# A change to a kernel

A Trainium2 kernel in raw Bass. Each change is traced through the code before it is run; then its result is given, and at the end why.

## The inputs

From the reference program:

~~~python
D_MODEL = 2048
BATCH = 1
SEQ = 256
DEPTH = 1
N_Q_HEADS = 16
N_KV_HEADS = 4
Q_GROUP = N_Q_HEADS // N_KV_HEADS
HEAD_DIM = 128
WINDOW = 128
BLOCK = 128
ATTN_WIDTH = N_Q_HEADS * HEAD_DIM
KV_WIDTH = N_KV_HEADS * HEAD_DIM
SSM_WIDTH = D_MODEL // 2
SSM_GROUP = 16
SSM_GROUPS = SSM_WIDTH // SSM_GROUP
SSM_STATE = 64
DT_MIN = 1e-3
DT_MAX = 1e-1
PEER_HEADS = 8
N_KEYS = 128
N_EXPERTS = N_KEYS * N_KEYS
PEER_QDIM = 256
PEER_HALF = PEER_QDIM // 2
PEER_TOPK = 16
PEER_TOKEN_BLOCK = 128
RMS_EPS = 1e-6
IN_WIDTH = ATTN_WIDTH + 2 * KV_WIDTH + SSM_WIDTH + 2 * D_MODEL
IN_SPLITS = (ATTN_WIDTH, ATTN_WIDTH + KV_WIDTH, ATTN_WIDTH + 2 * KV_WIDTH,
             ATTN_WIDTH + 2 * KV_WIDTH + SSM_WIDTH,
             ATTN_WIDTH + 2 * KV_WIDTH + SSM_WIDTH + D_MODEL)
DEPTH_2 = 2
GRID_W = 64
CTX_LEN = 256
Q_BLOCK = 128
ROPE_THETA = 10000.0
EPS = 1e-6
ALPHA = (2 * DEPTH_2) ** 0.25
BETA = (8 * DEPTH_2) ** -0.25
N_EVEN = (DEPTH_2 + 1) // 2
N_ODD = DEPTH_2 // 2
def setup_inputs(seed=0):
    out = dict(first_inputs(seed))
    for name, value in second_inputs(seed + 1).items():
        if name != "x":
            out[name + "_2"] = value
    return out
def setup_inputs(seed=0):
    import zlib
    import numpy as np
    out = dict(_drawn_inputs(seed))
    spreads = {}
    factors = {'mix_norm_g': 4.524,
     'q_norm_g': 8.0,
     'k_norm_g': 8.0,
     'attn_sink': 5.251,
     'ssm_a_re': 8.0,
     'ssm_b_re': 3.213,
     'ssm_b_im': 3.174,
     'ssm_c_re': 3.206,
     'ssm_c_im': 3.2,
     'ffn_norm_g': 3.051,
     'ctx_2': 8.0,
     'c_ctx_2': 4.546,
     'b_mod_2': 8.0,
     'a_q_norm_2': 8.0,
     'a_w_qb_2': 8.0,
     'a_kv_norm_2': 8.0,
     'a_w_kvb_2': 4.862,
     'c_w_in_2': 3.08,
     'c_q_norm_2': 8.0,
     'c_k_norm_2': 8.0,
     'c_w_out_2': 2.977}
    for name, (base, spread) in spreads.items():
        noise = np.random.default_rng([zlib.crc32(name.encode()), seed]).standard_normal(out[name].shape)
        drawn = base * np.exp(spread * noise) if base else spread * noise
        out[name] = __import__('jax').numpy.asarray(drawn.astype(out[name].dtype))
    for name, factor in factors.items():
        out[name] = (out[name] * factor).astype(out[name].dtype)
    return out
~~~

## The kernel

This version passes the check below. Parts that the changes do not touch are left out, as marked.

~~~python
from contextlib import ExitStack
import concourse.bass as bass
from concourse import mybir
import numpy as np
F32 = mybir.dt.float32
F32R = mybir.dt.float32r
U32 = mybir.dt.uint32
ALU = mybir.AluOpType
ACT = mybir.ActivationFunctionType
AX = mybir.AxisListType.X
P = 128
T = 256
D = 2048
KC = D // P
# ... lines 15 to 32 left out
D_, M_ = True, False
SLOTS = [(D_, M_, M_), (M_, M_), (D_, M_), (D_, M_), (M_, M_), (D_, M_), (D_, M_), (M_, M_)]
MIXED = {"mix": [t for slot in SLOTS for t in slot]}
MIX = len(MIXED["mix"])
UNITS = 64
G0, N0, A0 = {}, {}, {}
# ... lines 39 to 59 left out
CONST = {}
# ... lines 61 to 68 left out
class Tile:
    def __init__(self, phase, j, i=None, per=0, dper=None, acc=1, skip=0):
        self.i, self.gs = i, per
        self.ns = per if dper is None else dper
        g0 = G0[phase] + j + skip
        self.slot, self.g0 = g0 % RING, g0
        pat = MIXED.get(phase, [True])
        jd = sum(pat[t % len(pat)] for t in range(j + skip))
        self.n0 = N0[phase] + jd
        self.par = self.n0 % 2
        self.a0 = A0[phase] + (4 * jd if phase.startswith("mla") else jd)
    def loaded(self):
        return at(16 * (self.g0 // RING + 1), self.i, 16 * self.gs // RING)
    def done(self):
        return at(self.g0 + 1, self.i, self.gs)
    def bank(self):
        return self.a0 % 4
    def bank_free(self):
        return at(self.a0 // 4 + 1, self.i, self.ns // 4)
    def next(self):
        t = Tile.__new__(Tile)
        t.i, t.gs, t.ns, t.n0 = self.i, self.gs, self.ns, self.n0 + 1
        t.g0 = DENSE_AT[t.n0] if t.n0 < NDENSE else None
        t.slot = t.g0 % RING if t.g0 is not None else None
        t.par = t.n0 % 2
        return t
# ... lines 95 to 121 left out
def build(nc, stream, vecs, consts, x_in, ctx_in, ssm_b, ssm_c, subkeys, out):
    es = ExitStack()
    with es:
        base = (nc.sbuf_base + 31) // 32 * 32
        top = nc.sbuf_usable_end
        mem = {}
        def place(name, shape, dt, off):
            n = int(np.prod(shape[1:])) * 4
            assert base + off + n <= top, (name, off + n, top - base)
            mem[name] = nc.alloc_sbuf_tensor_at(name, shape, dt, offset=base + off)
            return mem[name]
        K = 1024
# ... lines 134 to 141 left out
        Dd = (base + o + 1792 + 768 + 191) // 256 * 256 + 64 - base
        X = place("X", [P, KC, T], F32, Dd)
        h_hi = place("h_hi", [P, KC, T], F32R, Dd + 16 * K)
# ... lines 145 to 148 left out
        TA = Dd + 112 * K
        sq = place("sq", [P, 2, 4, T], F32, TA)
        rs = place("rs", [P, 2, T], F32, TA + 8 * K)
        ht = place("ht", [P, KC, T], F32, Dd + 80 * K)
        sq5 = place("sq5", [P, 5, T], F32, TA)
        rq5 = place("rq5", [P, 5, T], F32, TA + 5 * K)
        sco = place("sco", [P, 2, T], F32, TA + 11 * K)
        prt = place("prt", [P, 2, T], F32, TA + 13 * K)
# ... lines 157 to 159 left out
        s5w = place("s5w", [P, 14, 64], F32, TA + 10 * K)
        b_st = place("b_st", [P, 2, 2, 2, P], F32, Dd + 4 * K)
        c_out = place("c_out", [P, 2, 8, 3, 32], F32, Dd + 8 * K)
        c_st = place("c_st", [P, 2, 8, 32], F32, Dd + 14 * K)
        rot = place("rot", [P, 3, 2, 16, 16], F32, Dd + 80 * K)
# ... lines 165 to 171 stand in the diff
        _nd = CONST["nd"][0]
        rt = cst[:, _nd:_nd + 512].rearrange("p (a b c) -> p a b c", a=2, b=16)
# ... lines 174 to 181 left out
        kt = place("kt", [P, 3, T], F32, TA)
        ix = place("ix", [P, 2, 3, P], F32, TA + 3 * K)
        sv = place("sv", [P, 2, PH, TOPK], F32, TA + 6 * K)
        qs = place("qs", [P, 4, T], F32, TA + 7 * K)
        tv = place("tv", [P, 2, 16, TOPK], F32, TA + 11 * K)
        ti = place("ti", [P, 2, 16, TOPK], F32, TA + 13 * K)
        vv = place("vv", [P, 4, 2, TOPK], F32, TA + 15 * K)
        ii = place("ii", [P, 4, 2, TOPK], U32, TA + 15 * K + 512)
        mt = place("mt", [P, P], F32, TA + 16 * K)
        cand = place("cand", [P, TOPK, TOPK], F32, TA + 7 * K)
        cand2 = place("cand2", [P, TOPK, TOPK], F32, TA + 8 * K)
        eq = place("eq", [P, 2, TOPK, TOPK], F32, TA + 9 * K)
        oh2 = place("oh2", [P, 2, 8, P], F32, TA + 3 * K)
        oh1 = place("oh1", [P, 2, 8, HE], F32, TA + 11 * K)
        wp_hi = place("wp_hi", [P, 2, T], F32R, TA + 3 * K)
        wp_lo = place("wp_lo", [P, 2, T], F32R, TA + 5 * K)
# ... lines 198 to 228 left out
        q1 = place("q1", [P, HEADS, T], F32, Dd + 112 * K)
        csp = place("csp", [P, KC, 32], F32, Dd)
# ... lines 231 to 237 stand in the diff
            return xt(7 * (n % 2) + part)
        SQ, ROOT, REC, NRM, ROT_A, ROT_B = range(6)
# ... lines 240 to 250 left out
        def C(name, a=0, b=None):
            s, n = CONST[name]
            return cst[:, s + a:s + (n if b is None else b)]
        banks = es.enter_context(nc.psum_tensor("banks", [P, 8, 512], F32))
        def bank(b, n=512, a=0):
            return banks[:, b, a:a + n]
        sems = {}
        def S(name):
            if name not in sems:
                sems[name] = es.enter_context(nc.semaphore(name))
            return sems[name]
# ... lines 262 to 264 left out
        acc_free = [S(f"acc_free{b}") for b in range(4)]
        HALF = BLK // 2
        def hi_split(act, t):
            if t.g0 is None:
                return
            act.wait_ge(tile_loaded[t.slot], t.loaded())
            if t.n0 >= 2:
                act.wait_ge(mm_done, at(DENSE_AT[t.n0 - 2] + 1, t.i, t.gs))
            for h in range(2):
                s = slice(h * HALF, (h + 1) * HALF)
                act.copy(w_hi[:, t.par, s], ring[:, t.slot, s]).then_inc(hi_done, 1)
        def lo_split(eng, t, h):
            if t.g0 is None:
                return
            eng.wait_ge(hi_done, at(2 * t.n0 + 2 - h, t.i, 2 * t.ns))
# ... lines 280 to 282 left out
        def wait_weights(pe, t):
            for h in range(2):
                pe.wait_ge(lo_done[h], at(t.n0 + 1, t.i, t.ns))
        def dense(pe, t, xh, xl, n=T, b=None, before={}):
            if b is None:
                b = t.bank()
                pe.wait_ge(acc_free[b], t.bank_free())
            pe.wait_ge(lo_done[1], at(t.n0 + 1, t.i, t.ns))
            for k in range(BLK):
                if k in before:
                    before[k]()
                if k == HALF:
                    pe.wait_ge(lo_done[0], at(t.n0 + 1, t.i, t.ns))
                for w, x in ((w_hi, xh), (w_lo, xh), (w_hi, xl)):
                    m = pe.matmul(bank(b, n), w[:, t.par, k], x(k), start=(k == 0 and w is w_hi and x is xh),
                                  stop=(k == BLK - 1 and x is xl))
            m.then_inc(mm_done, 1)
        def xh1(k): return h_hi[:, k]
        def xl1(k): return h_lo[:, k]
        def xm_hi(k): return m_hi[:, k]
        def xm_lo(k): return m_lo[:, k]
        def mix_at(v, n):
            return sum(len(slot) for slot in SLOTS[:v]) + n
        def dense_slot(c0, v):
            return Tile("mix", MIX * c0 + mix_at(v, 0))
        block = es.enter_context(nc.Block())
        @block.sync
        def _(sp):
            for q in range(2):
                sp.dma_start(X[:, 8 * q:8 * q + 8], x_in[:, 8 * q:8 * q + 8]).then_inc(S(f"x_in{q}"), 16)
# ... lines 313 to 322 left out
        def _(act):
            chain = Sig(act, S("act_chain"))
            act.dma_start(vec[:], vecs).then_inc(S("in_ready"), 16)
# ... lines 326 to 336 stand in the diff
            sqrt_table()
            for q in range(4):
# ... lines 339 to 345 stand in the diff
            def split_hi(src, dst, ready, done, n=4, w=4, b0=0):
                for q in range(n):
# ... lines 348 to 355 stand in the diff
                act.wait_ge(S("phs_ready"), c0 + 1)
                act.activation(tab[c0 % 2][:], ph[:, 0:2], ACT.Sin, scale=TURN).then_inc(S("tab_ready"), 1)
            for j in range(8):
                hi_split(act, Tile("u", j).next())
                if j == 0:
                    act.activation(cs[:], V("cvec", 0, 32).rearrange("p (k s) -> p k s", s=2), ACT.Silu)\
                        .then_inc(S("cs_ready"), 1)
                    act.activation(s5w[:, 0], V("ssm_ls", 0, 64), ACT.Exp).then_inc(S("s5_act"), 1)
# ... lines 364 to 369 left out
            for j in range(4):
                hi_split(act, Tile("v", j).next())
            def mod_out(b):
                act.wait_ge(mm_done, Tile("mix", MIX * (b // 3) + mix_at((1, 4, 7)[b % 3], 1)).done())
# ... lines 374 to 377 left out
            def mix_out(c0, v):
                t = dense_slot(c0, v)
                d = 5 * c0 + (0, 2, 3, 5, 6).index(v)
                act.wait_ge(mm_done, t.done())
                if d < 20:
                    m = act.copy(qku[:, d], bank(d % 2, T))
                else:
                    m = act.activation(gates[:, d - 8], bank(d % 2, T), ACT.Sigmoid)
                m.then_inc(S("mix_read"), 1)
            def gelu(c0):
                act.wait_ge(S("y_ready"), c0 + 1)
                act.activation(qku[:, 20 + c0], us2[:], ACT.Gelu).then_inc(S("gelu_done"), 1)
            for c0 in range(8):
                if c0 < 7:
# ... lines 392 to 394 left out
                    act.dma_start(c_st[:], ssm_c[c0 + 1]).then_inc(S("c_loaded"), 16)
                if c0:
                    mod_back(3 * c0 - 1)
# ... lines 398 to 423 stand in the diff
                act.activation(sq5[:, 0], qku[:, 16 + g], ACT.Square)
                act.activation(sq5[:, 1:5], qku[:, 4 * g:4 * g + 4], ACT.Square).then_inc(S("sq5_ready"), 1)
            def roots(g):
                act.wait_ge(S("norm5_done"), g + 1)
                if g:
                    act.wait_ge(S("qk_ready"), g)
                act.activation(rq5[:, 1:5], banks[:, 4:6, :].rearrange("p a (b t) -> p (a b) t", t=T),
                               ACT.Sqrt, bias=V("eps"), scale=1.0 / P)
                act.activation(rq5[:, 0], bank(6, T), ACT.Sqrt, bias=V("eps"), scale=1.0 / P)\
                    .then_inc(S("root5"), 1)
            squares(0)
# ... lines 435 to 441 stand in the diff
                            .then_inc(S("ya_hi_done"), 1)
                act.wait_ge(mm_done, t.done())
                act.activation(gates[:, j], bank(t.bank(), T), ACT.Sigmoid).then_inc(acc_free[t.bank()], 1)
                if j % 2 == 1 and j < 8:
                    roots(j // 2)
                    if j < 7:
                        squares(j // 2 + 1)
            def o_hi(q):
                act.wait_ge(S("o_ready"), 4 * q + 4)
                act.copy(h_hi[:, 4 * q:4 * q + 4], qku[:, 4 * q:4 * q + 4]).then_inc(S("o_hi_done"), 1)
            for h in range(HEADS):
# ... lines 453 to 458 left out
                hi_split(act, t.next())
# ... lines 460 to 468 left out
                if h in (5, 9, 13):
# ... lines 470 to 476 stand in the diff
                act.copy(m_hi[:, j], gates[:, j]).then_inc(S("m_hi_done"), 1)
            def wout_square(j):
# ... lines 479 to 485 stand in the diff
                if j:
# ... lines 487 to 489 left out
            wout_square(KC - 1)
# ... lines 491 to 497 stand in the diff
                act.wait_ge(mm_done, t.done())
# ... lines 499 to 504 left out
            def up_act(half):
                with act.Fori(0, 16, 1) as i:
                    for j in range(4):
                        hi_split(act, Tile(f"up{half}", j, i, 4).next())
            with act.Fori(0, SELECT, 1) as i:
                for j in range(4):
                    t = Tile("down0", j, i, 4)
                    hi_split(act, t.next())
# ... lines 513 to 515 left out
            with act.Fori(0, 16 - SELECT, 1) as i:
                for j in range(4):
                    t = Tile("down0", j, i, 4, skip=4 * SELECT)
                    hi_split(act, t.next())
# ... lines 520 to 522 left out
            with act.Fori(0, 16, 1) as i:
                for j in range(4):
                    t = Tile("down1", j, i, 4)
                    hi_split(act, t.next())
# ... lines 527 to 530 left out
            act.dma_start(x_save, X[:]).then_inc(S("x_saved"), 16)
# ... lines 532 to 537 left out
            for j in range(9):
                hi_split(act, Tile("lat", j).next())
            act.wait_ge(S("lat_read"), 9)
            for k in range(8):
                if k >= 2:
                    act.wait_ge(S("lsum_done"), k - 1)
                act.activation(lsq[:, k % 2], lat[:, k], ACT.Square).then_inc(S("lsq_ready"), 1)
# ... lines 545 to 549 left out
            with act.Fori(0, 8, 1) as i:
                tb, tc, tu, tg = (Tile("conv", j, i, 4) for j in range(4))
                hi_split(act, tb.next())
                hi_split(act, tc.next())
# ... lines 554 to 556 left out
                hi_split(act, tu.next())
                hi_split(act, tg.next())
# ... lines 559 to 568 left out
            for hh in range(2):
                for j in range(4 - hh):
# ... lines 571 to 575 left out
                    if j in (0, 3):
                        if j == 3:
                            act.wait_ge(S("ll_done"), 4)
                        for m in range(4):
                            dst = qn if j == 0 else qr
# ... lines 581 to 598 left out
            def act_out(name, layer, n):
# ... lines 600 to 619 left out
                for q in range(4):
# ... lines 621 to 623 left out
                    act.activation(lns[:, q % 2, :, 0:n], XX[:, 4 * q:4 * q + 4, 0:n], ACT.Square)\
# ... lines 625 to 630 left out
            def k_head_act(j):
                t = Tile("k1", j)
                act.wait_ge(acc_free[t.bank()], t.a0 // 4 + 2)
                act.activation(xt(0, 2), k1[:, j].rearrange("p (a t) -> p a t", a=2), ACT.Square)\
# ... lines 635 to 638 left out
            for j in range(4):
                hi_split(act, Tile("k1", j).next())
            for j in range(4):
                hi_split(act, Tile("v1", j).next())
                k_head_act(j)
            def q_square(h):
# ... lines 645 to 648 left out
                act.activation(head_slot(h, SQ), bank(t.bank(), T), ACT.Square).then_inc(S("qsq_ready"), 1)
# ... lines 650 to 653 left out
            for h in range(HEADS):
                hi_split(act, Tile("q1", h).next())
# ... lines 656 to 667 left out
            hi_split(act, Tile("attn1", 0).next())
            gate_silu(0)
            for h in range(HEADS):
# ... lines 671 to 674 left out
                if h + 1 < HEADS:
                    hi_split(act, Tile("attn1", h + 1).next())
# ... lines 677 to 683 left out
        @block.gpsimd
        def _(pool):
# ... lines 686 to 692 stand in the diff
            norm_lo(0)
            for j in range(8):
# ... lines 695 to 697 left out
            def rotation(u):
# ... lines 699 to 702 left out
                A_ = lambda a: a.unsqueeze(2).to_broadcast([P, 16, 16])
                B_ = lambda a: a.unsqueeze(1).to_broadcast([P, 16, 16])
                if u >= 3:
                    pool.wait_ge(S("pq_ready"), u - 2)
                for f, (p0, p1, p2, p3, op) in enumerate(((ca, cb, sa, sb_, ALU.subtract),
# ... lines 708 to 717 left out
            for u in range(UNITS):
                c0, v = u // 8, u % 8
                if v in (1, 2, 4, 5, 7):
                    lo_split(pool, dense_slot(c0, (0, 0, 2, 3, 3, 5, 6, 6)[v]).next(), 0)
                if u + 3 < UNITS:
                    rotation(u + 3)
            for j in range(12):
                lo_split(pool, Tile("gate", j).next(), 0)
# ... lines 726 to 736 left out
            pool.wait_ge(lo_done[1], N0["down0"] + 1)
# ... lines 738 to 744 left out
            def gates_pool(half):
# ... lines 746 to 749 left out
                with pool.Fori(0, 16, 1) as i:
                    for j in range(2):
                        b0 = lambda n: at(2 * 16 * half + j + n, i, 2)
                        ts = bass.ds(i * 16 + 8 * j, 8)
                        gt = kt[:, 2, ts].unsqueeze(2).to_broadcast([P, 8, HE])
                        pool.wait_ge(S("oh1_eq"), b0(1))
# ... lines 756 to 786 left out
        def _(dve):
# ... lines 788 to 809 left out
            def gains():
# ... lines 811 to 822 left out
                L(dve.tensor_tensor(W(11), W(9), are, ALU.mult))
                L(dve.tensor_tensor(W(12), W(8), aim, ALU.mult))
# ... lines 825 to 840 stand in the diff
                dve.wait_ge(S(f"x_in{q}"), 16)
            norm_apply(0, "mix_g")
            norm_lo(0)
            TABV = V("tab", 0, 32)
            def cols(a, c0):
                return a[:, 8 * c0:8 * c0 + 8].unsqueeze(2).to_broadcast([P, 8, 32])
            def phases_dve(c0):
                if c0:
                    dve.wait_ge(S("tab_ready"), c0)
                tb = TABV.unsqueeze(1).to_broadcast([P, 8, 32])
# ... lines 851 to 864 left out
            def coeffs_dve(c0):
                dve.wait_ge(S("c_loaded"), 16 * (c0 + 1))
                dve.wait_ge(S("tab_ready"), c0 + 1)
                if c0 >= 2:
                    dve.wait_ge(S("out_done"), 8 * (c0 - 1))
                kr, ki = cols(s5_kr, c0), cols(s5_ki, c0)
                co = c_out[:, c0 % 2]
# ... lines 872 to 879 left out
            for j in range(8):
# ... lines 881 to 883 left out
                dve.tensor_scalar(qku[:, 20 + j], bank(t.bank(), T), 1.0, None, ALU.mult)\
                    .then_inc(acc_free[t.bank()], 1)
# ... lines 886 to 892 stand in the diff
                if j == 3:
# ... lines 894 to 908 left out
                dve.sem_inc(acc_free[Tile("v", 2 + tt).bank()], 1)
# ... lines 910 to 916 stand in the diff
                dve.wait_ge(S("bu_done"), u + 1)
                src = turned(u, bank(4 + u % 2).rearrange("p (f t) -> p f t", f=2))
                dve.tensor_tensor(td[:], src, r[:, 0:1].to_broadcast([P, 2, T]), ALU.mult)
                if u:
                    dve.wait_ge(S("scanned"), u)
                dve.tensor_tensor(crossed, src, r[:, 1:2].to_broadcast([P, 2, T]), ALU.mult).then_inc(S("bu_free"), 1)
# ... lines 923 to 926 left out
            def scan(u):
                dve.wait_ge(S("td_ready"), u + 1)
                dec = s5_r[:, u:u + 1].to_broadcast([P, T])
                for z in range(2):
                    m = dve.tensor_tensor_scan(scanned[:, z], dec, crossed[:, 1 - z], 0.0, ALU.mult, ALU.add)
                m.then_inc(S("scanned"), 1)
# ... lines 933 to 942 stand in the diff
                dve.wait_ge(S("out_done"), 8 * c0 + 8)
                if c0:
                    dve.wait_ge(S("gelu_done"), c0)
                dve.scalar_tensor_tensor(us2[:], qku[:, 20 + c0], V("ssm_d", c0), bank(6, T), ALU.mult, ALU.add)\
                    .then_inc(S("y_ready"), 1)
            for b in (2, 3):
                dve.wait_ge(acc_free[b], A0["gate"] // 4 + 1)
            demod(0)
            mix_add(0)
            for u in range(UNITS):
                c0, v = u // 8, u % 8
                scan(u)
                if v == 1 and c0:
                    y_sum(c0 - 1)
                if u + 1 < UNITS:
                    demod(u + 1)
                remod(u)
                if u + 1 < UNITS:
                    mix_add(u + 1)
                if v in (1, 2, 4, 5, 7):
                    lo_split(dve, dense_slot(c0, (0, 0, 2, 3, 3, 5, 6, 6)[v]).next(), 1)
                if v == 3 and c0 < 7:
# ... lines 965 to 971 stand in the diff
                dve.scalar_tensor_tensor(qku[:, 16 + g], qku[:, 16 + g], V("kg"), rq5[:, 0], ALU.mult, ALU.mult)
                q = qku[:, 4 * g:4 * g + 4]
                dve.scalar_tensor_tensor(q, q, small[:, 0:1], rq5[:, 1:5], ALU.mult, ALU.mult)\
                    .then_inc(S("qk_ready"), 1)
# ... lines 976 to 981 stand in the diff
                                          ya_hi[:, 4 * q:4 * q + 4].bitcast(F32), ALU.subtract)\
# ... lines 983 to 985 left out
                if j == 10:
                    dve.wait_ge(S("mod_read"), 24)
# ... lines 988 to 994 stand in the diff
            def o_lo(q):
                dve.wait_ge(S("o_hi_done"), q + 1)
                s = slice(4 * q, 4 * q + 4)
                dve.tensor_tensor(h_lo[:, s], qku[:, s], h_hi[:, s].bitcast(F32), ALU.subtract)\
                    .then_inc(S("o_lo_done"), 1)
            for h in range(HEADS):
                t = Tile("glu", h)
                dve.wait_ge(S("scores_done"), h + 1)
                L(dve.scalar_tensor_tensor(sco[:].rearrange("p a t -> p (a t)"), C("nd"), V("slope", h),
# ... lines 1004 to 1035 left out
            for j in range(KC):
# ... lines 1037 to 1043 left out
                dve.wait_ge(acc_free[t.bank()], t.bank_free() + 1)
                dve.tensor_tensor(gates[:, j], gates[:, j], gates[:, 16 + j], ALU.add).then_inc(S("merged_ready"), 1)
# ... lines 1046 to 1052 stand in the diff
                dve.wait_ge(mm_done, t.done())
                dve.tensor_tensor(X[:, j], X[:, j], bank(t.bank(), T), ALU.add).then_inc(acc_free[t.bank()], 1)
            for b in range(4):
                dve.wait_ge(acc_free[b], 1 + A0["wq"] // 4)
# ... lines 1057 to 1079 left out
            io16 = C("iota", 0, TOPK).unsqueeze(1).to_broadcast([P, TOPK, TOPK])
            vals, idx = vv[:, 0, 0], ii[:, 0, 0]
            for i in range(PH):
                for tt in range(2):
                    val1, val2, key1, key2 = (a[:, tt, bass.ds(i * 2 + f, 1), :].rearrange("p a k -> p (a k)")
                                      for a in (tv, ti) for f in range(2))
                    rows = lambda a: a.unsqueeze(2).to_broadcast([P, TOPK, TOPK])
                    cols = lambda a: a.unsqueeze(1).to_broadcast([P, TOPK, TOPK])
# ... lines 1088 to 1102 left out
            for tt in range(2):
                L(dve.tensor_tensor(ix[:, tt, 2].rearrange("p (h k) -> p h k", k=TOPK), sv[:, tt],
                                    mt[:, 16 + 8 * tt:24 + 8 * tt].unsqueeze(2).to_broadcast([P, PH, TOPK]), ALU.mult))
            dve.sem_inc(S("ix_ready"), 1)
            dve.wait_ge(lo_done[1], N0["down0"] + 4 * SELECT + 1)
# ... lines 1108 to 1118 left out
            def gates_dve(half):
                dve.wait_ge(S("acts_done"), half + 1)
                dve.wait_ge(acc_free[(A0[f"up{half}"] - 1) % 4], (A0[f"up{half}"] - 1) // 4 + 2)
# ... lines 1122 to 1242 left out
            for hh in range(2):
                for j in range(4 - hh):
                    t = Tile(f"mla{hh}", j)
                    lo_split(dve, t.next(), 1)
                    if j in (1, 2):
                        dve.wait_ge(mm_done, t.done())
                        for m in range(4):
                            dst = kn if j == 1 else vn
                            dve.tensor_copy(dst[:, m], bank((t.a0 + m) % 4)).then_inc(acc_free[(t.a0 + m) % 4], 1)
# ... lines 1252 to 1406 left out
            att_out(HEADS - 1)
# ... lines 1408 to 1422 stand in the diff
            for j in range(8):
                dense(pe, Tile("u", j), xh1, xl1, before={} if j else h_waits(0))
            def bu(u):
                c0, v = u // 8, u % 8
                if v == 0:
# ... lines 1428 to 1434 stand in the diff
                                  start=True, stop=True)
                m.then_inc(S("bu_done"), 1)
            for j in range(4):
                t = Tile("v", j)
                wait_weights(pe, t)
                for tt in range(2):
# ... lines 1441 to 1443 left out
                    for c in range(4):
                        for n, (x, w) in enumerate(((h_hi, w_hi), (h_hi, w_lo), (h_lo, w_hi))):
# ... lines 1446 to 1451 left out
            def mod_tile(t, q):
                if q % 4 == 0 and q:
                    pe.wait_ge(S("mod_read"), q // 4)
                pe.wait_ge(tile_loaded[t.slot], t.loaded())
                for j in range(4):
                    m = pe.matmul(banks[32 * j:32 * j + 32, 7, :], csp[:, 4 * (q % 4) + j], ring[:, t.slot, 4 * j:4 * j + 4],
                                  start=(q % 4 == 0), stop=(q % 4 == 3))
                m.then_inc(mm_done, 1)
            def mod_turn(b):
                pe.wait_ge(S("mod_out"), b + 1)
                for n in range(4):
                    m = pe.matmul(bank(7, 2, 2 * n), mtmp[:, n * P:(n + 1) * P], C("pick", 0, 2), start=True, stop=True)
# ... lines 1464 to 1505 stand in the diff
                        pe.wait_ge(S("root5"), j // 2)
                    for a in range(2):
                        pe.matmul(bank(4 + a), C("ones"), sq5[:, 1 + 2 * a:3 + 2 * a], start=True, stop=True)
                    pe.matmul(bank(6, T), C("ones"), sq5[:, 0], start=True, stop=True).then_inc(S("norm5_done"), 1)
# ... lines 1510 to 1516 left out
            def probs_turn(h):
                pe.wait_ge(S("prb_ready"), h + 1)
                for kc in range(2):
                    for b in range(2):
                        m = pe.transpose(bank(6, P, kc * T + b * P), sco[:, b, kc * P:(kc + 1) * P], C("ident"))
# ... lines 1522 to 1532 left out
            for h in range(HEADS):
# ... lines 1534 to 1536 left out
                for half in range(2):
                    for k in range(8):
                        for n, (w, x) in enumerate(((w_hi, ya_hi), (w_lo, ya_hi), (w_hi, ya_lo))):
# ... lines 1540 to 1550 left out
                return lambda: pe.wait_ge(S("m_ready"), n)
            values(HEADS - 1)
# ... lines 1553 to 1561 stand in the diff
                if j >= 2:
                    wout_sum(j - 2)
# ... lines 1564 to 1574 left out
            for j in range(16):
                dense(pe, Tile("wq", j), xh1, xl1, before={} if j else h_waits(1))
# ... lines 1577 to 1581 left out
            with pe.Fori(0, 16, 1) as i:
                for j in range(4):
                    dense(pe, Tile("down0", j, i, 4), xh1, xl1)
            pe.wait_ge(S("ix_ready"), 1)
            for n in range(3):
                for tt in range(2):
                    m = pe.transpose(bank(4 + n, P, tt * P), ix[:, tt, n], C("ident"))
# ... lines 1589 to 1591 left out
            def gates_pe(half):
                with pe.Fori(0, 8, 1) as i:
                    for j in range(4):
                        b0 = lambda n: at(2 * 16 * half + j + n, i, 4)
                        pe.wait_ge(S("oh1_ready"), b0(1))
                        pe.wait_ge(S("oh2_ready"), b0(1))
# ... lines 1598 to 1601 left out
            def up_pe(half):
                pe.wait_ge(S("gates_in"), 32 * (half + 1))
                for b in range(4):
                    a = A0[f"up{half}"] + b
                    pe.wait_ge(acc_free[a % 4], a // 4 + 1)
                def tile(j, i, first):
# ... lines 1608 to 1610 left out
                    for k in range(BLK):
                        for n, (w, x) in enumerate(((w_hi, wp_hi), (w_lo, wp_hi), (w_hi, wp_lo))):
# ... lines 1613 to 1636 left out
            pe.matmul(bank(5), C("perm_m"), rk[:], start=True, stop=True).then_inc(S("swap_done"), 1)
# ... lines 1638 to 1746 left out
            def k_sum(j):
                pe.wait_ge(S("ksq_ready"), j + 1)
                pe.matmul(bank(4), C("ones"), xt(0, 2), start=True, stop=True).then_inc(S("ksum_done"), 1)
            def k_swap(j):
                pe.wait_ge(S("kn_ready"), j + 1)
                pe.matmul(bank(5, T), C("perm_g"), xt(6), start=True, stop=True).then_inc(S("kswap_done"), 1)
# ... lines 1753 to 1785 left out
            for h in range(HEADS):
# ... lines 1787 to 1791 left out
                for kc in range(4):
                    for b in range(2):
                        m = pe.transpose(bank(6 + kc // 2, P, kc % 2 * T + b * P),
                                         XX[:, 2 * b + kc // 2, T + kc % 2 * P:T + (kc % 2 + 1) * P], C("ident"))
# ... lines 1796 to 1805 left out
def lay_out(inp):
    f = np.float32
    A = {k: np.asarray(v) for k, v in inp.items()}
    def tiles(w):
        k, n = w.shape
        return w.reshape(k // P, P, n // P, P).transpose(2, 1, 0, 3).reshape(n // P, P, BLK * P)
    def tiles_k(w, per):
        k, n = w.shape
        return w.reshape(k // P, P, n // (per * P), per * P).transpose(2, 1, 0, 3).reshape(-1, P, BLK * P)
    def tiles_m(w):
        return w.reshape(-1, 4, P, 4 * P).transpose(0, 2, 1, 3).reshape(-1, P, BLK * P)
    w = tiles(A["w_in"][0])
    early = np.concatenate([w[0:20], w[44:64]])
    parts = [w[24:32], tiles_m(A["w_in"][0][:, 2560:3072])]
    wo = tiles(A["w_attn_o"][0])
    mod = np.concatenate([A["w_mod_2"][n].reshape(4, 4, P, 12, 512).transpose(3, 0, 2, 1, 4).reshape(48, P, BLK * P)
                          for n in range(2)])
    d, q = iter(early), iter(mod)
    parts += [np.stack([next(d) if p else next(q) for p in 8 * MIXED["mix"]]), w[32:44]]
    ga, gb = tiles_k(A["glu_w_a"][0], 2), tiles_k(A["glu_w_b"][0], 2)
    parts += [np.stack([ga, gb], 1).reshape(16, P, BLK * P)]
    parts += [wo, tiles(A["w_out"][0]), tiles(A["peer_w_query"][0])]
    down = A["peer_down"][0].reshape(P, P, KC, P).transpose(0, 3, 2, 1).reshape(P, P, BLK * P)
    up = A["peer_up"][0].reshape(P, P, D)
    parts += [down[0:64], up[0:64], down[64:], up[64:]]
    a = A["a_w_in_2"][0]
    rope = a[:, 4096:4160]
    parts += [tiles(np.concatenate([a[:, 3072:4096], rope, rope], 1))]
    cb, cc, cu, cg = (tiles(a[:, s:s + 1024]) for s in (0, 1024, 2048, 4160))
    parts += [np.stack([cb, cc, cu, cg], 1).reshape(32, P, BLK * P), tiles(a[:, 5184:])]
    qb = A["a_w_qb_2"][0].reshape(512, MLAH, 192)
    kvb = A["a_w_kvb_2"][0].reshape(512, MLAH, 256)
    for hh in range(2):
        s = slice(4 * hh, 4 * hh + 4)
        parts += [tiles_k(qb[:, s, :128].reshape(512, 512), 4), tiles_k(kvb[:, s, :128].reshape(512, 512), 4),
                  tiles_k(kvb[:, s, 128:].reshape(512, 512), 4)]
        if hh == 0:
            parts += [tiles_k(qb[:, :, 128:].reshape(512, 512), 4)]
    parts += [tiles(A["a_w_out_2"][0])]
    c = tiles(A["c_w_in_2"][0])
    parts += [c[16:20], tiles_m(A["c_w_in_2"][0][:, 2560:3072]), c[0:16], c[24:40], tiles(A["c_w_out_2"][0])]
    stream = np.concatenate(parts)
    assert stream.shape[0] == NTILES, (stream.shape, NTILES)
    def feat(v):
        return np.asarray(v).reshape(-1, P).T
    V = np.zeros((P, NVEC), f)
    def put(name, a):
        s, n = VEC[name]
        V[:, s:s + n] = a
# ... lines 1855 to 1863 stand in the diff
    put("lng", np.concatenate([feat(A["ln_g_2"][0]), feat(A["ln_g_2"][1])], 1))
    put("lnb", np.concatenate([feat(A["ln_b_2"][0]), feat(A["ln_b_2"][1])], 1))
    put("convw", np.concatenate([feat(A["a_conv_w_2"][0][n]) for n in range(3)], 1))
    put("aqn", feat(A["a_q_norm_2"][0])); put("akvn", feat(A["a_kv_norm_2"][0]))
    put("cqn", feat(A["c_q_norm_2"][0])); put("ckn", feat(A["c_k_norm_2"][0]))
    put("slope", np.exp2(-8.0 * (np.arange(16) + 1.0) / 16).astype(f)[None])
    put("eps", f(EPS)); put("halfpi", f(np.pi / 2))
    put("tab", np.concatenate([np.arange(16) * 16, np.arange(16)]).astype(f)[None])
# ... lines 1872 to 1879 left out
    putc("nd", np.where(dist <= P, -dist.astype(f), f(NEG)).reshape(P, 2 * T))
# ... lines 1881 to 1905 left out
    x = A["x"][0].reshape(T, KC, P).transpose(2, 1, 0)
    ctx = A["ctx_2"][0].reshape(T, KC, P).transpose(2, 1, 0)
    B = np.zeros((8, 4, 2, 16, 2, 2, 2, 64), f)
    Cm = np.zeros((8, 4, 2, 2, 64, 2, 2, 16), f)
    for ri, (bk, ck) in enumerate((("ssm_b_re", "ssm_c_re"), ("ssm_b_im", "ssm_c_im"))):
        b = A[bk][0].reshape(2, 8, 4, 2, 64, 16)
        cc_ = A[ck][0].reshape(2, 8, 4, 2, 16, 64)
        for g in range(2):
# ... lines 1914 to 1920 stand in the diff
    return {"stream": c_(stream.reshape(NTILES, P, BLK, P)), "vecs": V, "consts": Cc, "x_in": c_(x),
            "ctx_in": c_(ctx), "ssm_b": c_(ssm_b), "ssm_c": c_(ssm_c), "subkeys": c_(sk)}
def kernel(**inputs):
# ... lines 1924 to 1933 left out
    return np.ascontiguousarray(got.transpose(2, 1, 0)).reshape(1, T, D)
~~~

## The check

Each version is built for the chip and then run in the instruction-level simulator with its race detector on. The run must end, and the outputs must be finite and agree with the reference within bounds. A version can fail by a data race, a semaphore race, a deadlock, NaN or inf, wrong values, a read of memory that it has not written, or a refusal by the build. The simulator fills memory that was never written with NaN and refuses most reads of bytes that still belong to an earlier tile.

## Change 1, to the kernel above

~~~diff
--- before.py
+++ after.py
@@ -165,7 +165,7 @@
         ph = place("ph", [P, 3, 8, 32], F32, Dd + 86 * K)
         tab0 = place("tab0", [P, 2, 8, 32], F32, Dd + 89 * K)
         us2 = place("us2", [P, T], F32, Dd + 91 * K)
-        pq = place("pq", [P, 2, 2, 2, T], F32, TA)
+        pq = [place(f"pq{n}", [P, 2, 2, T], F32, TA + (0, 4, 10)[n] * K) for n in range(3)]
         td = place("td", [P, 2, T], F32, TA + 8 * K)
         tab1 = place("tab1", [P, 2, 8, 32], F32, TA + 14 * K)
         tab = [tab0, tab1]
@@ -231,7 +231,6 @@
         mtmp = place("mtmp", [P, 512], F32, Dd + 2 * K)
         modf = mods[:].rearrange("p l m s -> p (l m s)")
         x_save = nc.dram_tensor("x_save", [P, KC, T], F32).ap()
-        print("TA left", top-(base+TA), "Dd", Dd, "nsem", None)
         def xt(a, n=1):
             return XX[:, a:a + n, T:N2]
         def head_slot(n, part):
@@ -326,11 +325,11 @@
             act.dma_start(cst[:, 0:2 * P], consts[:, 0:2 * P]).then_inc(S("in_ready"), 16)
             act.dma_start(cst[:, 2 * P:], consts[:, 2 * P:]).then_inc(S("cst_in"), 16)
             def norm_square(r, q, n, dst):
-                act.activation(dst, X[:, q:q + n], ACT.Square).then_inc(S(f"sq_ready{r}"), 1)
+                act.activation(dst, X[:, q:q + n], ACT.Square).then_inc(S("sq_ready"), 1)
             def norm_root(r, n):
-                act.wait_ge(S(f"sum_done{r}"), n)
+                act.wait_ge(S("sum_done"), n + 4 * r)
                 act.activation(rs[:, 0], bank(6, T), ACT.Sqrt, bias=V("eps"), scale=1.0 / D)\
-                    .then_inc(S(f"root{r}"), 1)
+                    .then_inc(S("root"), 1)
             def sqrt_table():
                 act.activation(small[:, 8:9], V("eps"), ACT.Sqrt)
             act.wait_ge(S("in_ready"), 32)
@@ -339,7 +338,7 @@
                 if q % 2 == 0:
                     act.wait_ge(S(f"x_in{q // 2}"), 16)
                 if q >= 2:
-                    act.wait_ge(S("sum_done0"), q - 1)
+                    act.wait_ge(S("sum_done"), q - 1)
                 norm_square(0, 4 * q, 4, sq[:, q % 2])
             hi_split(act, Tile("u", 0))
             norm_root(0, 4)
@@ -348,8 +347,8 @@
                     if ready is not None:
                         act.wait_ge(ready, q + 1 + b0)
                     act.copy(dst[:, w * q:w * q + w], src[:, w * q:w * q + w]).then_inc(done, 1)
-            split_hi(ht, h_hi, S("ht_ready0"), S("h_hi_done0"))
-            act.wait_ge(S("ht_ready0"), 4)
+            split_hi(ht, h_hi, S("ht_ready"), S("h_hi_done"))
+            act.wait_ge(S("ht_ready"), 4)
             act.dma_start(b_st[:, 0], ssm_b[0]).then_inc(S("b_loaded"), 16)
             act.dma_start(c_st[:], ssm_c[0]).then_inc(S("c_loaded"), 16)
             def tables(c0):
@@ -398,26 +397,25 @@
                 mix_out(c0, 0)
                 hi_split(act, dense_slot(c0, 0).next())
                 mod_out(3 * c0)
+                hi_split(act, dense_slot(c0, 2).next())
                 mod_back(3 * c0)
-                hi_split(act, dense_slot(c0, 2).next())
+                mix_out(c0, 2)
                 if c0:
                     gelu(c0 - 1)
-                mix_out(c0, 2)
+                hi_split(act, dense_slot(c0, 3).next())
                 mix_out(c0, 3)
-                hi_split(act, dense_slot(c0, 3).next())
                 if c0 < 7:
                     tables(c0 + 1)
                 mod_out(3 * c0 + 1)
+                hi_split(act, dense_slot(c0, 5).next())
                 mod_back(3 * c0 + 1)
-                hi_split(act, dense_slot(c0, 5).next())
                 mix_out(c0, 5)
+                hi_split(act, dense_slot(c0, 6).next())
                 mix_out(c0, 6)
-                hi_split(act, dense_slot(c0, 6).next())
                 mod_out(3 * c0 + 2)
             mod_back(23)
             act.wait_ge(S("rot_ready"), 2 * UNITS)
-            act.dma_start(C("nd"), consts[:, _nd:_nd + 512]).then_inc(S("nd_back"), 16)
-            gelu(7)
+            act.dma_start(C("nd"), consts[:, _nd:_nd + 512]).then_inc(S("back"), 16)
             def squares(g):
                 if g:
                     act.wait_ge(S("norm5_done"), g)
@@ -435,7 +433,8 @@
             for j in range(12):
                 t = Tile("gate", j)
                 hi_split(act, t.next())
-                if j == 0:
+                if j == 1:
+                    gelu(7)
                     act.wait_ge(S("gelu_done"), 8)
                     for q in range(2):
                         act.copy(ya_hi[:, 4 * q:4 * q + 4], qku[:, 20 + 4 * q:24 + 4 * q])\
@@ -470,7 +469,7 @@
                     o_hi(h // 4 - 1)
             o_hi(3)
             act.wait_ge(mm_done, G0["attno"])
-            act.dma_start(X[:], x_in).then_inc(S("x_back"), 16)
+            act.dma_start(X[:], x_in).then_inc(S("back"), 16)
             for j in range(KC):
                 hi_split(act, Tile("attno", j).next())
                 act.wait_ge(S("merged_ready"), j + 1)
@@ -479,7 +478,7 @@
                 t = Tile("wout", j)
                 act.wait_ge(acc_free[t.bank()], t.bank_free() + 1)
                 if j >= 8:
-                    act.wait_ge(S("sum_done1"), j - 7)
+                    act.wait_ge(S("sum_done"), 4 + j - 7)
                 norm_square(1, j, 1, sq[:, j // 4 % 2, j % 4:j % 4 + 1])
             for j in range(KC):
                 hi_split(act, Tile("wout", j).next())
@@ -491,7 +490,7 @@
             norm_root(1, KC)
             act.wait_ge(mm_done, G0["wq"])
             act.dma_start(sk[:], subkeys).then_inc(S("sk_loaded"), 16)
-            split_hi(ht, h_hi, S("ht_ready1"), S("h_hi_done1"))
+            split_hi(ht, h_hi, S("ht_ready"), S("h_hi_done"), b0=4)
             for j in range(16):
                 t = Tile("wq", j)
                 hi_split(act, t.next())
@@ -686,7 +685,7 @@
             def norm_lo(r):
                 for q in range(2):
                     c = slice(4 * q, 4 * q + 4)
-                    pool.wait_ge(S(f"h_hi_done{r}"), q + 1)
+                    pool.wait_ge(S("h_hi_done"), 4 * r + q + 1)
                     pool.tensor_tensor(h_lo[:, c], ht[:, c], h_hi[:, c].bitcast(F32), ALU.subtract)\
                         .then_inc(S("h_pool"), 1)
             lo_split(pool, Tile("u", 0), 0)
@@ -825,16 +824,16 @@
                 L(dve.tensor_tensor(W(11), W(11), W(12), ALU.subtract))
                 L(dve.tensor_tensor(s5_ki, W(11), W(10), ALU.mult))
             def norm_apply(r, gain):
-                dve.wait_ge(S(f"root{r}"), 1)
+                dve.wait_ge(S("root"), r + 1)
                 chain.link(dve.reciprocal(rs[:, 1], rs[:, 0]))
                 for q in range(4):
                     for k in range(4 * q, 4 * q + 4):
                         m = dve.scalar_tensor_tensor(ht[:, k], X[:, k], V(gain, k), rs[:, 1], ALU.mult, ALU.mult)
-                    m.then_inc(S(f"ht_ready{r}"), 1)
+                    m.then_inc(S("ht_ready"), 1)
             def norm_lo(r):
                 for q in range(2, 4):
                     c = slice(4 * q, 4 * q + 4)
-                    dve.wait_ge(S(f"h_hi_done{r}"), q + 1)
+                    dve.wait_ge(S("h_hi_done"), 4 * r + q + 1)
                     dve.tensor_tensor(h_lo[:, c], ht[:, c], h_hi[:, c].bitcast(F32), ALU.subtract)\
                         .then_inc(S("h_dve"), 1)
             for q in range(2):
@@ -886,7 +885,7 @@
                 if j == 0:
                     decay()
                 if j == 1:
-                    dve.wait_ge(S("ht_ready0"), 4)
+                    dve.wait_ge(S("ht_ready"), 4)
                     L(dve.memset(csp[:], 0.0))
                     dve.wait_ge(S("cs_ready"), 1)
                     dve.tensor_copy(csp[:, :, 0:2], cs[:]).then_inc(S("csp_ready"), 1)
@@ -910,7 +909,7 @@
             crossed = bank(2).rearrange("p (z t) -> p z t", z=2)
             scanned = bank(3).rearrange("p (z t) -> p z t", z=2)
             def turned(u, a):
-                return a[:, :, ::-1] if u % 2 else a
+                return a[:, :, ::-1] if u % 8 >= 4 else a
             def demod(u):
                 r = rot[:, u % 3].rearrange("p f a b -> p f (a b)")
                 dve.wait_ge(S("rot_ready"), 2 * (u + 1))
@@ -933,10 +932,10 @@
             def remod(u):
                 r = rot[:, u % 3].rearrange("p f a b -> p f (a b)")
                 dve.wait_ge(S("scanned"), u + 1)
-                if u >= 2:
-                    dve.wait_ge(S("out_done"), u - 1)
+                if u >= 3:
+                    dve.wait_ge(S("out_done"), u - 2)
                 for f in range(2):
-                    m = dve.tensor_tensor(turned(u, pq[:, u % 2, f]), scanned, r[:, f:f + 1].to_broadcast([P, 2, T]),
+                    m = dve.tensor_tensor(turned(u, pq[u % 3][:, f]), scanned, r[:, f:f + 1].to_broadcast([P, 2, T]),
                                           ALU.mult)
                 m.then_inc(S("pq_ready"), 1)
             def y_sum(c0):
@@ -965,7 +964,6 @@
                     phases_dve(c0 + 1)
                 if v == 6 and c0 < 7:
                     coeffs_dve(c0 + 1)
-            y_sum(7)
             def heads_scaled(g):
                 dve.wait_ge(S("root5"), g + 1)
                 L(dve.reciprocal(rq5[:], rq5[:]))
@@ -976,6 +974,8 @@
             for j in range(12):
                 lo_split(dve, Tile("gate", j).next(), 1)
                 if j == 0:
+                    y_sum(7)
+                if j == 2:
                     for q in range(2):
                         dve.wait_ge(S("ya_hi_done"), q + 1)
                         dve.tensor_tensor(ya_lo[:, 4 * q:4 * q + 4], qku[:, 20 + 4 * q:24 + 4 * q],
@@ -988,7 +988,7 @@
                     for layer in range(2):
                         L(dve.tensor_tensor(mods[:, layer], mods[:, layer],
                                             V("bmod", 48 * layer, 48).unsqueeze(2).to_broadcast([P, 48, 2]), ALU.add))
-            dve.wait_ge(S("nd_back"), 16)
+            dve.wait_ge(S("back"), 16)
             def o_read(h):
                 dve.wait_ge(S("pv_done"), h + 1)
                 dve.tensor_copy(qku[:, h], bank(7, T)).then_inc(S("o_ready"), 1)
@@ -1046,7 +1046,7 @@
                 if j:
                     merged_lo(j - 1)
             merged_lo(KC - 1)
-            dve.wait_ge(S("x_back"), 16)
+            dve.wait_ge(S("back"), 32)
             for j in range(KC):
                 t = Tile("wout", j)
                 lo_split(dve, t.next(), 1)
@@ -1408,15 +1408,14 @@
             dve.wait_ge(S("att_read"), HEADS)
             dve.sem_inc(S("mixed"), 1)
             dve_out("cout", 1, T)
-        print("sems", len(sems))
         @block.tensor
         def _(pe):
             pe.wait_ge(S("in_ready"), 32)
             for q in range(4):
-                pe.wait_ge(S("sq_ready0"), q + 1)
+                pe.wait_ge(S("sq_ready"), q + 1)
                 for k in range(4):
                     m = pe.matmul(bank(6, T), C("ones"), sq[:, q % 2, k], start=(q + k == 0), stop=(q + k == 6))
-                m.then_inc(S("sum_done0"), 1)
+                m.then_inc(S("sum_done"), 1)
             def h_waits(r):
                 return {0: lambda: pe.wait_ge(S("h_pool"), 2 * r + 1), 4: lambda: pe.wait_ge(S("h_pool"), 2 * r + 2),
                         8: lambda: pe.wait_ge(S("h_dve"), 2 * r + 1), 12: lambda: pe.wait_ge(S("h_dve"), 2 * r + 2)}
@@ -1428,7 +1427,7 @@
                     pe.wait_ge(S("b_loaded"), 16 * (c0 + 1))
                 if u >= 2:
                     pe.wait_ge(S("bu_free"), u - 1)
-                j, d = v // 2, v % 2
+                d, j = v // 4, v % 4
                 s_ = slice(32 * j, 32 * j + 32)
                 for f in range(2):
                     m = pe.matmul(bank(4 + u % 2, T, f * T), b_st[s_, c0 % 2, d, f], qku[s_, 20 + c0],
@@ -1464,42 +1463,44 @@
                 m.then_inc(S("mod_turned"), 1)
             def ssm_out(u):
                 c0, v = u // 8, u % 8
-                j = v // 2
-                pe.wait_ge(S("pq_ready"), u + 1)
+                pe.wait_ge(S("pq_ready"), u + 2)
                 if v == 0 and c0:
                     pe.wait_ge(S("y_ready"), c0)
                 for n, (sel, f, z) in enumerate(((0, 0, 0), (2, 0, 1), (2, 1, 0), (1, 1, 1))):
-                    m = pe.matmul(banks[32 * j:32 * j + 32, 6, 0:T], c_out[:, c0 % 2, v, sel], pq[:, u % 2, f, z],
-                                  start=(v % 2 == 0 and n == 0), stop=(v % 2 == 1 and n == 3))
-                m.then_inc(S("out_done"), 1)
+                    for w in range(2):
+                        j = (v + w) % 4
+                        m = pe.matmul(banks[32 * j:32 * j + 32, 6, 0:T], c_out[:, c0 % 2, v + w, sel], pq[(u + w) % 3][:, f, z],
+                                      start=(v < 4 and n == 0), stop=(v >= 4 and n == 3))
+                        if n == 3:
+                            m.then_inc(S("out_done"), 1)
             pe.wait_ge(S("csp_ready"), 1)
             q = 0
             for u in range(UNITS):
                 c0, v = u // 8, u % 8
                 if u + 1 < UNITS:
                     bu(u + 1)
+                tiles = [Tile("mix", MIX * c0 + mix_at(v, n)) for n in range(len(SLOTS[v]))]
+                if SLOTS[v][0]:
+                    t = tiles.pop(0)
+                    d = t.n0 - N0["mix"]
+                    if d < 2:
+                        pe.wait_ge(acc_free[d], A0["gate"] // 4 + 1)
+                    else:
+                        pe.wait_ge(S("mix_read"), d - 1)
+                    dense(pe, t, xh1, xl1, b=d % 2)
                 if v in (0, 2, 5) and q:
                     mod_turn(q // 4 - 1)
-                for n, is_dense in enumerate(SLOTS[v]):
-                    t = Tile("mix", MIX * c0 + mix_at(v, n))
-                    if is_dense:
-                        d = t.n0 - N0["mix"]
-                        if d < 2:
-                            pe.wait_ge(acc_free[d], A0["gate"] // 4 + 1)
-                        else:
-                            pe.wait_ge(S("mix_read"), d - 1)
-                        dense(pe, t, xh1, xl1, b=d % 2)
-                    else:
-                        mod_tile(t, q)
-                        q += 1
-                if u:
-                    ssm_out(u - 1)
+                if u and u % 2 == 0:
+                    ssm_out(u - 2)
+                for t in tiles:
+                    mod_tile(t, q)
+                    q += 1
             mod_turn(23)
             pe.wait_ge(S("mix_read"), 40)
             for j in range(12):
                 dense(pe, Tile("gate", j), xh1, xl1)
                 if j == 0:
-                    ssm_out(UNITS - 1)
+                    ssm_out(UNITS - 2)
                 if j % 2 == 1 and j < 8:
                     pe.wait_ge(S("sq5_ready"), j // 2 + 1)
                     if j > 1:
@@ -1553,9 +1554,9 @@
             for j in range(KC):
                 dense(pe, Tile("attno", j), xh1, xl1, before={4 * n: o_wait(n + 1) for n in range(4)} if j == 0 else {})
             def wout_sum(j):
-                pe.wait_ge(S("sq_ready1"), j + 1)
+                pe.wait_ge(S("sq_ready"), 4 + j + 1)
                 pe.matmul(bank(6, T), C("ones"), sq[:, j // 4 % 2, j % 4], start=(j == 0), stop=(j == KC - 1))\
-                    .then_inc(S("sum_done1"), 1)
+                    .then_inc(S("sum_done"), 1)
             for j in range(KC):
                 dense(pe, Tile("wout", j), xm_hi, xm_lo,
                       before={4 * n: m_wait(4 * n + 4) for n in range(4)} if j == 0 else {})
@@ -1855,9 +1856,9 @@
     put("mix_g", feat(A["mix_norm_g"][0])); put("qg", feat(A["q_norm_g"][0])); put("kg", feat(A["k_norm_g"][0]))
     put("sink", np.broadcast_to(A["attn_sink"][0], (P, 16))); put("ffn_g", feat(A["ffn_norm_g"][0]))
     for nm, key in (("ssm_re", "ssm_a_re"), ("ssm_im", "ssm_a_im")):
-        put(nm, A[key][0].reshape(2, 8, 4, 2, 64).transpose(3, 4, 1, 2, 0).reshape(P, 64))
+        put(nm, A[key][0].reshape(2, 8, 4, 2, 64).transpose(3, 4, 1, 0, 2).reshape(P, 64))
     ls = np.broadcast_to(A["ssm_log_step"][0].reshape(2, 8, 4, 2, 1), (2, 8, 4, 2, 64))
-    put("ssm_ls", ls.transpose(3, 4, 1, 2, 0).reshape(P, 64))
+    put("ssm_ls", ls.transpose(3, 4, 1, 0, 2).reshape(P, 64))
     put("ssm_d", feat(A["ssm_d"][0]))
     put("cvec", np.stack([feat(A["c_2"][0]), feat(A["c_ctx_2"])], 2).reshape(P, 32))
     put("bmod", np.concatenate([feat(A["b_mod_2"][0]), feat(A["b_mod_2"][1])], 1))
@@ -1914,7 +1915,7 @@
             B[:, :, g, :, :, ri, g, :] = b[:, :, :, g].transpose(1, 2, 4, 0, 3)
             Cm[:, :, :, g, :, ri, g, :] = cc_[:, :, :, g].transpose(1, 2, 0, 4, 3)
     ssm_b = B.reshape(8, P, 2, 2, P)
-    ssm_c = Cm.reshape(8, 8, P, 2, 32).transpose(0, 2, 3, 1, 4)
+    ssm_c = Cm.transpose(0, 2, 1, 3, 4, 5, 6, 7).reshape(8, 8, P, 2, 32).transpose(0, 2, 3, 1, 4)
     sk = np.stack([A["peer_sub_keys_1"][0], A["peer_sub_keys_2"][0]], 1)
     sk = sk.reshape(16, P, P).transpose(2, 0, 1)
     c_ = np.ascontiguousarray
~~~

### Trace

1. Hunks in order.
 - `pq` becomes three tiles at TA+0K, +4K and +10K. A print goes.
 - `sq_ready`, `sum_done`, `root`, `ht_ready` and `h_hi_done` are each merged over the two norms, with offsets.
 - The ACT mix loop is reordered. `nd_back` and `x_back` become `back`. `gelu(7)` moves from before `squares(0)` to gate j=1.
 - `csp` waits on the merged `ht_ready`. `turned` reverses on `u % 8 >= 4`. `remod` uses `pq[u % 3]` and waits `out_done` u-2.
 - `y_sum(7)` moves to DVE gate j=0, the `ya_lo` block to j=2.
 - `bu` takes `d, j = v // 4, v % 4`. `ssm_out` does a pair of units. PE mix order puts the dense tile first, then ssm, then mod tiles. The final call is `ssm_out(62)`.
 - The host layout of `ssm_re`, `ssm_im`, `ssm_ls` and `ssm_c` changes to direction-major.

2. Merged norm semaphores. Round 0 gives `sum_done` 4, and `norm_root(0, 4)` waits 4. Round 1 gives 16 more: `norm_root(1, KC)` waits 16+4=20, and `wout_square(8)` waits 4+1=5, the first round-1 sum. `sq_ready` waits are 4+j+1, `root` waits 1 and 2, and `split_hi` with b0=4 waits 5 to 8. `h_hi_done` in round 1 waits 4+q+1. Each of these has one incrementing engine, so no count can be met by a different increment.

3. `back`: is value 16 met by either DMA? The X reload is issued after `mm_done` reaches `G0["attno"]`. That needs the head phase, whose scores work on DVE follows `dve.wait_ge(S("back"), 16)`. The second DMA cannot be in flight at the first wait, and 32 needs both complete. Closed.

4. Sizes of `pq`: [P,2,2,T] F32 is 4096 bytes. pq0 is TA+0..4K, pq1 4..8K, `td` 8..10K, pq2 10..14K, `tab1` 14..16K. None of these touch. pq2 covers `s5w` (14*64*4=3584 bytes, 10..13.5K). The visible writers of `W(n)` on DVE run before `remod(2)`, each followed by its `L` wait. `s5_ki` is named as a destination apart from W, but its placement is left out, so nothing is concluded there.

5. PE/DVE progress.
 - At PE u=2, `ssm_out(0)` waits `pq_ready` 2 (remod 0 and 1) and raises `out_done` to 2. `remod(3)` waits 1, satisfied by unit 0, the previous user of pq0.
 - At u=32, `ssm_out(30)` waits 32. `remod(31)` needs 29, given by `ssm_out(28)`.
 - At the end, `ssm_out(62)` waits 64, and `remod(63)` needs 61, while `ssm_out(60)` has given 62. No cycle.
 - `y_sum(c0-1)` at v=1 waits 8*c0, given by `ssm_out(8*c0-2)` at PE u=8*c0. The following `ssm_out(8*c0)` waits `y_ready` c0, issued before `remod(8*c0+1)`.

6. Accumulation in bank 6. Unit v writes quadrant v%4. v=0..3 start and v=4..7 accumulate, each quadrant receiving eight matmuls. The Trainium skill (PSUM) says zero regions are per bank and quadrant, so interleaving different quadrants with w is independent. Each start is the first in its quadrant. Sound.

7. Layout. `bu` reads direction v//4 and group v%4. `ssm_c` is transposed to direction before group and then merged to 8, index v=4d+j. Vectors use (1,0,2), giving column 8*c0+4d+j. `turned` reverses for v>=4. All agree.

8. Now the moved `gelu(7)`. The question is what it ordered. Before the change, ACT ran `gelu(7)`, which does `act.wait_ge(S("y_ready"), 8)`. DVE gives that only after `out_done` 64, so all reads of `pq` were over. Then came `squares(0)`, writing `sq5`, [P,5,T] at TA: 5 KiB, TA+0..5K. That is all of pq0 and the first KiB of pq1.

9. After the change ACT runs `mod_out(23)`, `mod_back(23)`, the `rot_ready` 128 wait, the `nd` DMA issue, then `squares(0)`. In `squares`, `if g:` guards the only wait and g is 0. The two `activation` writes to `sq5` follow at once. Unit 63 uses `pq[63 % 3]` = pq[0], at TA+0..4K. DVE writes it in `remod(63)`, and PE reads it in `ssm_out(62)` with w=1, inside gate j=0.

10. Does any earlier ACT wait imply these two finished?
 - `rot_ready` 128: Pool's `rotation(63)` waits only `pq_ready` 61, which is `remod(60)`.
 - `mod_back(23)` body is left out; its natural source is PE's `mod_turn(23)`. PE issues that before `ssm_out(62)`. PE's latest prior `pq_ready` wait is in `ssm_out(60)` at u=62: `pq_ready` 62, covering `remod(61)`. `bu(63)` waits `bu_free` 62, i.e. `demod(61)`.
 - PE's last mix dense is in slot v=6; its lo half is split by DVE at v=5. The v=7 split is for gate 0, which PE runs after `mod_turn(23)`. At u=63 PE runs only mod tiles.
 - `mix_out(7, 6)` depends on that same v=6 dense.
 None reaches `remod(63)` or the final `ssm_out`.

11. Could the other side wait for ACT? `remod(63)` waits `scanned` 64 and `out_done` 61. `ssm_out(62)` waits `pq_ready` 64. Neither waits `sq5_ready`, whose PE wait comes at gate j=1. So the `sq5` write is unordered with a DVE write and a PE read of TA+0..4K. ACT, DVE and PE are separate instruction streams ordered only by semaphores, by the Trainium skill's big-picture page.

12. The new gate order otherwise. DVE j=0 `y_sum(7)` follows PE gate 0 plus `ssm_out(62)`. ACT j=1 then runs gelu and the `ya_hi` copies, and DVE j=2 reads them. PE needs no gate tile that these block, so there is no deadlock. `gelu(7)` orders the copies after it; it no longer precedes `squares(0)`.

13. The forecast is a data race: `squares(0)` against `remod(63)` and `ssm_out(62)` over pq0. The missing order is there on every schedule. Corrupted values could follow, but the race is met first. The remaining uncertainty is the left-out body of `mod_back`.

Verdict before the run: it fails with a data race (chance of passing: 6 in 100).

### Result

The version failed with a data race.

~~~text
RaceCondition: Single-core race (core 0)
WRITE(sq5_65) without proper synchronization with prior op WRITE(pq0_77) which is DVE instruction #772, but this WRITE is only synchronized with DVE instructions through #761.
Prior Instruction I-5362 : DVE TensorTensor wait:S[out_done]>=61 out=[dt.float32@pq0_77_set+255:[[1024, 128], [256, 2], [-1, 256]]] in=[dt.float32@banks_set+1536:[[4096, 128], [1, 512]], dt.float32@rot_73_set:[[1536, 128], [0, 2], [1, 256]]] op=AluOpType.mult 
Current Instruction I-676 : ACT Activation out=[dt.float32@sq5_65_set:[[1280, 128], [1, 256]]] in=[dt.float32@qku_59_set+4096:[[7168, 128], [1, 256]], 0, 1, 0] func=ActivationFunctionType.Square 
~~~

## Trying a fix

Steps 8 to 11 found it: I-676, `squares(0)`, writes sq5_65 synchronized only through DVE #761, before #772, `remod(63)` (I-5362, `out_done` 61), finishes pq0_77. Moving `gelu(7)` also freed gate j=1's bank 6 sum from `y_sum(7)`'s read. `squares(0)` after `gelu(7)` restores both; an earlier `y_ready` wait deadlocks.

~~~diff
--- before.py
+++ after.py
@@ -430,5 +430,4 @@
                 act.activation(rq5[:, 0], bank(6, T), ACT.Sqrt, bias=V("eps"), scale=1.0 / P)\
                     .then_inc(S("root5"), 1)
-            squares(0)
             for j in range(12):
                 t = Tile("gate", j)
@@ -436,4 +435,5 @@
                 if j == 1:
                     gelu(7)
+                    squares(0)
                     act.wait_ge(S("gelu_done"), 8)
                     for q in range(2):
~~~

`gelu(7)` waits `y_ready` 8, which follows `remod(63)` and `out_done` 64, so both pq0 accesses precede the squares, and `sq5_ready` 1 puts the bank 6 sum after `y_sum(7)`. PE needs that count only after gate 1, whose high half ACT splits at j=0; gate 2's split precedes the gelu, so no cycle shows. Counts and space are unchanged. The left-out placements of `s5_kr` and `s5_ki`, beside the new pq2, remain the main risk. Chance of passing: 84 in 100.

The patched version passed the check.

The pass confirms that nothing left-out, `s5_kr` and `s5_ki` included, breaks the check; the patched version was not run on a chip. The patch cures the race and keeps the later `gelu(7)`, giving up the squares' overlap with gate 0. "an earlier `y_ready` wait deadlocks" holds ahead of the loop, not at j == 0 after `hi_split`. No run tested the bank 6 order alone.

## Why change 1 failed

The rule comes from the Trainium skill's big-picture page: engines run in parallel and synchronize only through semaphores. Before the change, `gelu(7)` stood directly before `squares(0)`, and its wait for `y_ready` 8 covered every use of `pq` and the read of bank 6. A chip is exposed too: `sq5[:, 0]` could be overwritten by `remod(63)`, or the square could overwrite products that PE has yet to read. Actual damage there depends on timing.

The trace in hindsight. Steps 8 to 11 decided it and hold; the message confirms the DVE write of the pair. The PE read in `ssm_out(62)` is not named by the message; it follows from the code as a second conflict of the same write. Step 12 did not follow the moved `y_sum(7)` to its read of bank 6, which the sum at gate j == 1 overwrites; that order too hung on `gelu(7)`, and no run reported its loss.

Step 10 rested partly on left-out lines, the `mod_back` body among them. The result settles that doubt, since ACT was ordered with DVE only through #761. Step 4 left the placement of `s5_ki` open; the patched version keeps the same `pq` placement, and its pass settles that for the simulator. That pass also bears out, for the simulator, what steps 5 to 7 conclude and what step 12 says of deadlock.

To carry over. When a call containing a wait is moved later on an engine, check each access it used to precede, and that nothing else orders, against every buffer that shares its bytes, including the last user of a newly rotated slot, and check what other engines took from that order, such as the reuse of a PSUM bank.
